# A change to a kernel

A Trainium2 kernel in raw Bass. Each change is traced through the code before it is run; then its result is given, and at the end why.

## The inputs

From the reference program:

~~~python
D_MODEL = 1024
BATCH = 1
SEQ = 256
DEPTH = 2
N_MIXERS = 2
N_REC_LAYERS = (DEPTH + 1) // 2
N_ATT_LAYERS = DEPTH // 2
EPS = 1e-6
D_RNN = D_MODEL
RG_BLOCKS = 4
RG_BW = D_RNN // RG_BLOCKS
CONV_W = 4
RG_C = 8.0
H_ATT = 16
D_QK = 64
D_V = 64
D_LAT = 128
H_IDX = 8
D_IDX = 64
TOPK_MAX = 256
Q_BLOCK = 128
ATT_SCALE = D_QK ** -0.5
IDX_W_SCALE = (H_IDX ** -0.5) * (D_IDX ** -0.5)
ATT_IN_SPLITS = [H_ATT * D_QK,
                 H_ATT * D_QK + D_LAT,
                 H_ATT * D_QK + D_LAT + H_IDX * D_IDX,
                 H_ATT * D_QK + D_LAT + H_IDX * D_IDX + D_IDX]
ATT_IN_DIM = ATT_IN_SPLITS[-1] + H_IDX
NUM_BUCKETS = 32
MAX_DISTANCE = 128
MAX_EXACT = NUM_BUCKETS // 2
D_FF = 4 * D_MODEL
DEPTH_2 = 1
GRID_W = 64
CTX_LEN = 256
D_BRANCH = D_MODEL // 2
NA_HEAD_DIM = 64
NA_HEADS = D_BRANCH // NA_HEAD_DIM
WIN_ROWS = 8
WIN_COLS = 16
Q_COLS = 16
BAND_COLS = min(Q_COLS + WIN_COLS, GRID_W)
SHORT_CONV_W = 3
CONF_CONV_W = 31
N_BRANCH = 3
NEG_INF = -1e30
def setup_inputs(seed=0):
    out = dict(first_inputs(seed))
    for name, value in second_inputs(seed + 1).items():
        if name != "x":
            out[name + "_2"] = value
    return out
def setup_inputs(seed=0):
    import zlib
    import numpy as np
    out = dict(_drawn_inputs(seed))
    spreads = {}
    factors = {'rec_b_a': 8.0,
     'rec_b_x': 8.0,
     'att_kv_norm_g': 7.488,
     'ctx_2': 2.742,
     'q_norm_g_2': 8.0,
     'k_norm_g_2': 8.0,
     'rpb_2': 52.912,
     'conv_conf_b_2': 8.0,
     'ln_conf_g_2': 5.851,
     'ln_conf_b_2': 25.811}
    for name, (base, spread) in spreads.items():
        noise = np.random.default_rng([zlib.crc32(name.encode()), seed]).standard_normal(out[name].shape)
        drawn = base * np.exp(spread * noise) if base else spread * noise
        out[name] = __import__('jax').numpy.asarray(drawn.astype(out[name].dtype))
    for name, factor in factors.items():
        out[name] = (out[name] * factor).astype(out[name].dtype)
    return out
~~~

## The kernel

This version passes the check below. Parts that the changes do not touch are left out, as marked.

~~~python
import math
import numpy as np
import concourse.bass as bass
from concourse import mybir
ACT = mybir.ActivationFunctionType
ALU = mybir.AluOpType
AX = mybir.AxisListType
F32 = mybir.dt.float32
F32R = mybir.dt.float32r
D = 1024
T = 256
EPS = 1e-6
FF = 4096
NEG = -1e30
NRAW = 5
NW = 6
AHEAD_H = 5
AHEAD_L = 4
XR_WHOLE = (0, 1, 4, 5, 6, 7)
VEC_COLS = (
    ("mix0", 8), ("mlp0", 8), ("mix1", 8), ("mlp1", 8), ("fin", 8),
    ("conv_w", 32), ("conv_b", 8), ("b_a", 8), ("b_x", 8), ("lam", 8),
    ("kvg", 1), ("g2", 8), ("b_ada", 24), ("qg", 1), ("kg", 1),
    ("short_w", 12), ("conf_w", 124), ("conf_b", 4), ("ln_g", 4), ("ln_b", 4),
)
CON_COLS = (("ident", 128), ("causal", 384), ("window", 64), ("sel", 2),
            ("i1024", 2), ("i128", 2), ("i512", 2), ("bucket", 384))
KEPT = 584
def columns(cols):
    at, n = {}, 0
    for name, c in cols:
        at[name] = (n, n + c)
        n += c
    return at, n
class Engine:
    def __init__(self, sem):
        self.sem, self.n, self.ops, self.known = sem, 0, [], {}
    def __call__(self, fn, *after, inc=True):
        waits = wanted(after, self.known)
        for sem, value, seen in waits:
            for s, v in seen.items():
                if self.known.get(s, 0) < v:
                    self.known[s] = v
        self.ops.append(([(s, v) for s, v, _ in waits], fn, inc))
        if not inc:
            return None
# ... lines 47 to 50 left out
    def play(self, engine):
        for waits, fn, inc in self.ops:
            for sem, value in waits:
                engine.wait_ge(sem, value)
            ins = fn(engine)
            if inc:
                ins.then_inc(self.sem, 1)
def wanted(after, known):
    best = {}
    todo = list(after)
    while todo:
        tok = todo.pop()
        if tok is None:
            continue
# ... lines 65 to 75 left out
class Ring:
    def __init__(self, items):
        self.items, self.i = [x if isinstance(x, Buf) else Buf(x) for x in items], -1
    def next(self):
        for _ in self.items:
            self.i = (self.i + 1) % len(self.items)
            b = self.items[self.i]
            if not b.busy:
                b.busy = True
                return b
        raise AssertionError("every buffer is in use")
    def held(self):
        return all(b.busy for b in self.items)
class Buf:
    def __init__(self, t):
        self.t, self.free, self.busy = t, (), False
    def done(self, *toks):
        self.free, self.busy = toks, False
# ... lines 94 to 96 left out
):
    semaphores = []
    def sem(name):
        semaphores.append(nc.alloc_semaphore(name))
        return semaphores[-1]
    PE, A, V, G = (Engine(sem(n)) for n in ("s_pe", "s_act", "s_dve", "s_pool"))
    SP = Engine(sem("s_sp"))
    VC, NVEC = columns(VEC_COLS)
    CC, NCON = columns(CON_COLS)
    top = [16512]
    END = 229344
    def place(name, shape, dt=F32, at=None):
# ... lines 109 to 112 left out
        if at is None:
            off = top[0]
            top[0] += size
        else:
            off = at[0]
            at[0] += size
        assert off + size <= END, (name, off + size - END)
        return nc.alloc_sbuf_tensor_at(name, list(shape), dt, offset=off)
    CON = place("sb_con", [128, KEPT])
    assert CC["bucket"][0] == KEPT
    VEC = place("sb_vec", [128, NVEC])
    RAW = [place(f"raw{i}", [128, 2048]) for i in range(NRAW)]
    WH = [place(f"wh{i}", [128, 1024], F32R) for i in range(NW)]
    WL = [place(f"wl{i}", [128, 1024], F32R) for i in range(NW)]
    X = place("x", [128, 8, 256])
    XH = place("xh", [128, 8, 256], F32R)
    XL = place("xl", [128, 8, 256], F32R)
    RS = place("rs", [128, 256])
    SQA = place("sqa", [128, 256])
    SQB = [place(f"sqb{i}", [128, 256]) for i in range(2)]
    SQX = place("sqx", [128, 256])
    TMP = Ring([place(f"tmp{i}", [128, 256]) for i in range(4)])
    NEGH = place("negh", [128, 32])
    TINY = place("tiny", [128, 64])
    ADA = place("ada", [128, 24])
    ADC = place("adc", [128, 16])
    SMALL = place("small", [128, 128])
    GX, GC, G0, LNH = (place(n, [128, 8]) for n in ("gx", "gc", "g0", "lnh"))
    HALF = top[0]
    top[0] += 16384
    ARENA = top[0]
    def vc(name, i=0, n=1):
        lo = VC[name][0] + i
        return VEC[:, lo:lo + n]
    def cc(name):
        return CON[:, CC[name][0]:CC[name][1]]
    ident = cc("ident")
    PSUM = [nc.alloc_psum_tensor(f"ps{i}", [128, 512], F32) for i in range(6)]
    PAIR = nc.alloc_psum_tensor("ps67", [128, 1024], F32)
    MAIN = Ring(PSUM[0:4])
    AUX = [Buf(p) for p in PSUM[4:6] + [PAIR[:, 0:512], PAIR[:, 512:1024]]]
    def act(out, in_, func, *after, scale=1.0, bias=0.0, accum=None):
        return A(lambda e: e.activation(out, in_, func, bias=bias, scale=scale, accum_out=accum), *after)
    def copy(out, in_, *after, scale=1.0):
        return A(lambda e: e.activation(out, in_, ACT.Copy, scale=scale), *after)
    def tt(out, a, b, op, *after, eng=V):
        return eng(lambda e: e.tensor_tensor(out, a, b, op=op), *after)
    def ts(out, a, s1, op0, *after, s2=None, op1=None, eng=V):
        if op1 is None:
            return eng(lambda e: e.tensor_scalar(out, a, s1, None, op0=op0), *after)
        return eng(lambda e: e.tensor_scalar(out, a, s1, s2, op0=op0, op1=op1), *after)
    def stt(out, a, s, b, op0, op1, *after, accum=None):
        return V(lambda e: e.scalar_tensor_tensor(out, a, s, b, op0=op0, op1=op1, accum_out=accum), *after)
    def mm(out, lhsT, rhs, *after, start=True, stop=True, inc=None):
        return PE(lambda e: e.matmul(out, lhsT, rhs, start=start, stop=stop), *after,
                  inc=stop if inc is None else inc)
    def transpose(out, in_, *after, inc=True):
        return PE(lambda e: e.matmul(out, in_, ident, is_transpose=True), *after, inc=inc)
    def f32(ap):
        return ap.bitcast(F32)
    dma_n = {}
    def dma(out, in_, s, *after, eng=SP):
        eng(lambda e: e.dma_start(out, in_).then_inc(s, 16), *after, inc=False)
        dma_n[s] = dma_n.get(s, 0) + 16
        return (s, dma_n[s], {**eng.known, s: dma_n[s]})
# ... lines 178 to 180 left out
    def pair(names, w, k0, c0, cols=256, nk=8):
        src = w[k0:k0 + nk * 128, c0:c0 + cols].rearrange("(k p) c -> p k c", p=128)
        n = nk * cols
        ci = len(chunks)
        chunks.append(([(slice(0, n), nk, src)], len(names)))
        for j, name in enumerate(names):
            def view(raw, j=j):
                return raw[:, 0:n].rearrange("p (k c) -> p k c", k=nk)[:, :, j * 128:(j + 1) * 128]
            uses.append((name, ci, view))
    def plan():
        for j in range(2):
            pair([f"xr{j}"], rec_w_in, 0, 1024 + j * 128, cols=128)
        for j in (5, 6, 7):
            pair([f"xr{2 * j - 8}", f"xr{2 * j - 7}"], rec_w_in, 0, j * 256)
        for j in range(4):
            pair([f"gate{2 * j}", f"gate{2 * j + 1}"], rec_w_in, 0, j * 256)
# ... lines 197 to 203 left out
        for j in range(2):
            src = w_in2[:, 1024 + j * 256:1280 + j * 256].rearrange("(k p) c -> p k c", p=128)
            chunks.append(([(slice(0, 2048), 8, src)], 2))
            for u in range(2):
                uses.append((f"v2.{j}.{u}", len(chunks) - 1, lambda raw, u=u: raw[:, u * 1024:(u + 1) * 1024]
                             .rearrange("p (k c) -> p k c", k=4)))
        for j in range(2):
# ... lines 211 to 220 left out
        for i, w in ((1, w_out_b), (0, w_out_a), (2, w_out_c)):
            for j in range(4):
                pair([f"m{i}.{2 * j}", f"m{i}.{2 * j + 1}"], w_in2, 0, 5632 + i * 1024 + j * 256)
                src = w[:, j * 256:(j + 1) * 256].rearrange("(k p) c -> p k c", p=128)
                chunks.append(([(slice(0, 1024), 4, src)], 1))
                uses.append((f"out{i}.{j}", len(chunks) - 1,
                             lambda raw: raw[:, 0:1024].rearrange("p (k c) -> p k c", k=4)))
        for j in range(4):
            pair([f"fo{2 * j}", f"fo{2 * j + 1}"], w_o2, 0, j * 256)
    def plan_mlp(l):
        for j in range(16):
            pair([f"up{l}.{2 * j}", f"up{l}.{2 * j + 1}"], mlp_up[l], 0, j * 256)
        for j in range(4):
            for k in range(4):
                pair([f"dn{l}.{2 * j}.{k}", f"dn{l}.{2 * j + 1}.{k}"], mlp_down[l], k * 1024, j * 256)
    def plan_att():
        src = att_w_in[:, 1536:1736].rearrange("(k p) c -> p k c", p=128)
        ci = len(chunks)
        chunks.append(([(slice(0, 1600), 8, src)], 2))
        def view(raw, lo, hi):
            return raw[:, 0:1600].rearrange("p (k c) -> p k c", k=8)[:, :, lo:hi]
        uses.append(("qi3", ci, lambda raw: view(raw, 0, 128)))
        uses.append(("kw", ci, lambda raw: view(raw, 128, 200)))
        pair(["c", "qi0"], att_w_in, 0, 1024)
        pair(["qi1", "qi2"], att_w_in, 0, 1280)
        ci = len(chunks)
        chunks.append(([(slice(0, 2048), 2, att_kv.rearrange("p (c k) -> p c k", c=2))], 2))
        for j, name in enumerate(("uk", "uv")):
            uses.append((name, ci, lambda raw, j=j: raw[:, j * 1024:(j + 1) * 1024].rearrange(
                "p (k c) -> p k c", k=8)))
        for j in range(4):
# ... lines 252 to 255 left out
    WHOLE = {f"xr{f}" for f in XR_WHOLE}
    split = [u for u in uses if u[0] not in WHOLE]
    whole = [u for u in uses if u[0] in WHOLE]
    class Stream:
        def __init__(self):
            self.loaded, self.highs, self.lows, self.taken = 0, 0, 0, 0
            self.tok = [None] * len(chunks)
            self.left = [c[1] for c in chunks]
            self.readers = [[] for _ in chunks]
            self.w = Ring(list(zip(WH, WL)))
            self.tiles = {}
        def load(self, limit=None):
            while self.loaded < (len(chunks) if limit is None else limit):
                c = self.loaded
                prev = c - NRAW
                if prev >= 0 and self.left[prev]:
                    return
                after = self.readers[prev] if prev >= 0 else ()
                s = s_raw[c % NRAW]
                for sl, nk, src in chunks[c][0]:
                    dst = RAW[c % NRAW][:, sl].rearrange("p (k c) -> p k c", k=nk)
                    self.tok[c] = dma(dst, src, s, after)
                self.loaded += 1
        def used(self, c, *toks):
            self.readers[c].extend(toks)
            self.left[c] -= 1
            self.load()
        def high(self):
            name, c, view = split[self.highs]
            assert c < self.loaded
            b = self.w.next()
            b.raw = view(RAW[c % NRAW])
            nk, cols = b.raw.shape[1], b.raw.shape[2]
            b.H, b.L = (x[:, 0:nk * cols].rearrange("p (k c) -> p k c", k=nk) for x in b.t)
            b.th = copy(b.H, b.raw, self.tok[c], b.free)
            self.tiles[self.highs] = b
            self.highs += 1
        def low(self):
            b = self.tiles[self.lows]
            b.tl = tt(b.L, b.raw, f32(b.H), ALU.subtract, b.th, b.free)
            self.used(split[self.lows][1], b.th, b.tl)
            self.lows += 1
        def take(self, name):
            i = self.taken
            assert split[i][0] == name, (split[i][0], name)
            ahead_h = min(AHEAD_H, 1 + i // 2)
            ahead_l = min(AHEAD_L, ahead_h)
            while self.highs < min(i + ahead_h + 1, len(split)):
                if self.highs > i and self.w.held():
                    break
                self.high()
                if self.lows < min(i + ahead_l + 1, self.highs - 1):
                    self.low()
            while self.lows < min(i + ahead_l + 1, self.highs):
                self.low()
            self.taken += 1
            return self.tiles.pop(i)
        def take_whole(self, name):
            n, c, view = whole.pop(0)
            assert n == name, (n, name)
            return view(RAW[c % NRAW]), self.tok[c], c
# ... lines 317 to 327 left out
    RIW = place("riw", [128, 4, 2, 2, 256], at=[HALF])
    s_ri = [sem(f"s_ri{n}") for n in range(4)]
    t_ri = []
    for n in range(4):
        for m, w in enumerate((rec_w_a, rec_w_x)):
            t = dma(RIW[:, n, m], w[n].rearrange("(j p) i -> p j i", p=128), s_ri[n])
        t_ri.append(t)
        if n == 1:
            ws.load(5)
    ws.load()
    t_negh = G(lambda e: e.memset(NEGH[:], -0.5))
    def tile_mm(out, w, xh, xl, xth, xtl, order=range(8), free=(), start=True, stop=True, keep=False, first=0):
        n = len(order)
        tok = None
        for i, k in enumerate(order):
            wi = first + i
            mm(out, w.H[:, wi], xh[:, k], w.th, xth[k], free, start=start and i == 0, stop=False)
            mm(out, w.H[:, wi], xl[:, k], xtl[k], start=False, stop=False)
            tok = mm(out, w.L[:, wi], xh[:, k], w.tl, start=False, stop=stop and i == n - 1, inc=i == n - 1)
        if not keep:
            w.done(tok)
        return tok
    state = {"sqa": (), "sqb": [(), ()], "rs": (), "rs2": (), "tiny": (), "rstok": ()}
    VAR, RST = TINY[:, 0:2], TINY[:, 2:4]
    class Rms:
        def __init__(self, squared=False, dst=None):
            self.t_acc, self.t_last, self.phase, self.squared, self.dst = None, None, 0, squared, dst
            self.tok = self.tok2 = None
        def add(self, t, src, tok):
            if t == 0:
                self.t_acc = act(SQA[:], src, ACT.Square, tok, state["sqa"])
                return
            b = SQB[t % 2]
            ts_ = act(b[:], src, ACT.Square, tok, state["sqb"][t % 2])
            if t < 7:
                self.t_acc = tt(SQA[:], SQA[:], b[:], ALU.add, ts_, self.t_acc)
                state["sqb"][t % 2] = self.t_acc
            else:
                self.t_last = ts_
        def step(self):
            self.phase += 1
            if self.phase == 1:
                p = AUX[0]
                inv = cc("i1024")
                for b in range(2):
                    o = p.t[:, 2 * b:2 * b + 2]
                    mm(o, SQA[:, b * 128:(b + 1) * 128], inv, self.t_acc, t_con, p.free, start=True, stop=False)
                    tok = mm(o, SQB[1][:, b * 128:(b + 1) * 128], inv, self.t_last, start=False, stop=True)
                state["sqa"] = tok
                state["sqb"][1] = tok
                tv = ts(VAR, p.t[:, 0:4:2], EPS, ALU.add, tok, state["tiny"])
                p.done(tv)
                self.t_rst = tt(RST, VAR, NEGH[:, 0:2], ALU.pow, tv, t_negh, state["rstok"], eng=G)
                state["tiny"] = self.t_rst
            elif self.phase == 2:
                p = AUX[1]
                for b in range(2):
                    tok = mm(p.t[:, b * 128:(b + 1) * 128], RST[:, b:b + 1].to_broadcast([128, 128]), ident,
                             self.t_rst, p.free, t_con)
                state["rstok"] = tok
                if self.squared:
                    self.tok2 = act(RS[:], p.t[:, 0:256], ACT.Square, tok, state["rs"])
                    p.done(self.tok2)
                elif self.dst is not None:
                    self.tok = copy(self.dst[:], p.t[:, 0:256], tok)
                    p.done(self.tok)
                else:
                    self.tok = copy(RS[:], p.t[:, 0:256], tok, state["rs"])
                    p.done(self.tok)
        @property
        def ready(self):
            return self.phase >= 2
# ... lines 400 to 402 left out
    def scale_split(t, gain):
        xth[t] = copy(XH[:, t], X[:, t], xt[t], x_free[0], t_in, scale=gain)
        xtl[t] = stt(XL[:, t], X[:, t], gain, f32(XH[:, t]), ALU.mult, ALU.subtract, xth[t], x_free[0])
    def add_to_x(t, src, tok, rms, gain):
        xt[t] = tt(X[:, t], X[:, t], src, ALU.add, tok, xt[t], xth[t], xtl[t])
        scale_split(t, gain)
        rms.add(t, X[:, t], xt[t])
        return xt[t]
    s_out = sem("s_out")
    ov = outT.rearrange("(t p) n -> p t n", p=128)
    def out_tile(t):
        dma(ov[:, t], X[:, t], s_out, xt[t])
    def run(n, mmf, evac, rms, need_rs=True):
        pend = []
        for i in range(n):
            pend.append((i, mmf(i)))
            if rms and not rms.ready:
                rms.step()
            if not need_rs or rms is None or rms.ready:
                for p in pend:
                    evac(*p)
                pend = []
        assert not pend
    at = [ARENA]
    XRP = place("xrp", [128, 8, 260], at=at)
    XC = place("xc", [128, 8, 256], at=at)
    YH = place("yh", [128, 8, 256], F32R, at=at)
    YL = place("yl", [128, 8, 256], F32R, at=at)
    GL = place("gl", [128, 8, 256], at=at)
    RR = place("rr", [128, 8, 256], at=at)
    II = place("ii", [128, 8, 256], at=at)
    XG = GL
    TH = XRP[:, :, 0:256]
    t_pad = G(lambda e: e.memset(XRP[:, :, 0:3], 0.0))
    rms = Rms()
    xgt = [None] * 8
    for t in range(8):
        xgt[t] = ts(XG[:, t], X[:, t], vc("mix0", t), ALU.mult, t_x[t // 2], t_in)
        rms.add(t, X[:, t], xt[t])
    for t in range(8):
        xth[t] = copy(XH[:, t], XG[:, t], xgt[t])
        xtl[t] = tt(XL[:, t], XG[:, t], f32(XH[:, t]), ALU.subtract, xth[t])
    S = [SMALL[:, 8 * i:8 * i + 8] for i in range(11)]
    lam = vc("lam", 0, 8)
    cneg, cpos, t_c = S[9], S[10], [None]
    rate = [
        lambda q: stt(S[0], lam, -1.0, lam, ALU.mult, ALU.max, t_in),
        lambda q: act(S[1], S[0], ACT.Exp, q, scale=-1.0),
        lambda q: ts(S[2], S[1], 2.0, ALU.add, q),
        lambda q: V(lambda e: e.reciprocal(S[3], S[2]), q),
        lambda q: tt(S[4], S[1], S[3], ALU.mult, q),
        lambda q: tt(S[5], S[4], S[4], ALU.mult, q),
        lambda q: ts(S[6], S[5], 1.0 / 13, ALU.mult, q),
    ] + [
        lambda q, n=n: stt(S[6], S[6], 1.0 / n, S[5], ALU.add, ALU.mult, q) for n in (11, 9, 7, 5, 3)
    ] + [
        lambda q: stt(S[6], S[6], 1.0, S[4], ALU.add, ALU.mult, q),
        lambda q: ts(S[7], lam, -1.0, ALU.mult, q, s2=0.0, op1=ALU.max),
        lambda q: stt(S[8], S[6], 2.0, S[7], ALU.mult, ALU.add, q),
        lambda q: ts(S[9], S[8], -8.0, ALU.mult, q),
        lambda q: ts(S[10], S[8], 8.0, ALU.mult, q),
    ]
    def decay_rate(n=1):
        for _ in range(min(n, len(rate))):
            t_c[0] = rate.pop(0)(t_c[0])
    ct = [None] * 8
    def xr_mm(f, between=None):
        b = MAIN.next()
        o = b.t[:, 0:256]
        if f in XR_WHOLE:
            w, tw, c = ws.take_whole(f"xr{f}")
            for k in range(8):
                if k == 4 and between:
                    between()
                tok = mm(o, w[:, k], XG[:, k], tw, xgt[k], b.free, start=k == 0, stop=k == 7)
            ws.used(c, tok)
            return b, tok
        w = ws.take(f"xr{f}")
        if between:
            tile_mm(o, w, XH, XL, xth, xtl, order=range(4), free=b.free, stop=False, keep=True)
            between()
            return b, tile_mm(o, w, XH, XL, xth, xtl, order=range(4, 8), start=False, first=4)
        return b, tile_mm(o, w, XH, XL, xth, xtl, free=b.free)
    t_xr = [None] * 8
    def xr_evac(f, bt):
        b, tok = bt
        q = tt(XRP[:, f, 3:259], b.t[:, 0:256], RS[:], ALU.mult, tok, rms.tok)
        b.done(q)
        state["rs"] = q
        t_xr[f] = q, act(XC[:, f], XRP[:, f, 0:256], ACT.Identity, q, t_pad, scale=vc("conv_w", f), bias=vc("conv_b", f))
    def taps(f):
        q = t_xr[f]
        for k in range(1, 4):
            q = stt(XC[:, f], XRP[:, f, k:k + 256], vc("conv_w", 8 * k + f), XC[:, f], ALU.mult, ALU.add, q)
            decay_rate(2)
        ct[f] = q
    gt = [None] * 8
    gate_bank = {}
    def gate_mm(f):
        w, b = ws.take(f"gate{f}"), MAIN.next()
        tok = tile_mm(b.t[:, 0:256], w, XH, XL, xth, xtl, free=b.free)
        if f == 7:
            x_free[0] = tok
        gate_bank[f] = b, tok
    def gate_evac(f):
        b, tok = gate_bank.pop(f)
        q = tt(GL[:, f], b.t[:, 0:256], RS[:], ALU.mult, tok)
        b.done(q)
        state["rs"] = q
        gt[f] = q
    it, rt, thk, xct = [None] * 8, [None] * 8, [None] * 8, [None] * 8
    ri_banks = Ring([AUX[2], AUX[3], AUX[0], AUX[1]])
    def block_gates(n):
        for t in (2 * n, 2 * n + 1):
            for m in range(2):
                b = ri_banks.next()
                for j in range(2):
                    k = 2 * n + j
                    tok = mm(b.t[:, 0:256], RIW[:, n, m, j, 128 * (t % 2):128 * (t % 2) + 128], XC[:, k], t_ri[n],
                             ct[k], b.free, start=j == 0, stop=j == 1)
                dst, bias = (RR, "b_a") if m == 0 else (II, "b_x")
                q = act(dst[:, t], b.t[:, 0:256], ACT.Sigmoid, tok, bias=vc(bias, t))
                b.done(q)
                if m == 0:
                    rt[t] = q
                else:
                    it[t] = q
        xct[2 * n] = xct[2 * n + 1] = tok
        for t in (2 * n, 2 * n + 1):
            thk[t] = act(TH[:, t], RR[:, t], ACT.Tanh, rt[t], t_c[0], ct[t], scale=cpos[:, t:t + 1])
    def input_gate(n):
        for t in (2 * n, 2 * n + 1):
            it[t] = tt(II[:, t], II[:, t], XC[:, t], ALU.mult, it[t], ct[t])
    q_a, q_v, q_s = {}, {}, {}
    yth, ytl = [None] * 8, [None] * 8
    def decay(tiles):
        def squared(t):
            b = TMP.next()
            q = act(b.t[:], RR[:, t], ACT.Square, q_a[t], b.free)
            q_v[t] = stt(TH[:, t], b.t[:], 1.0, TH[:, t], ALU.add, ALU.mult, q, thk[t])
            b.done(q_v[t])
        for n, t in enumerate(tiles):
            q_a[t] = act(RR[:, t], RR[:, t], ACT.Exp, thk[t], scale=cneg[:, t:t + 1])
            if n:
                squared(tiles[n - 1])
        squared(tiles[-1])
    def scan(tiles):
        def run_(t):
            q_s[t] = V(lambda e: e.tensor_tensor_scan(XC[:, t], RR[:, t], II[:, t], 0.0, op0=ALU.mult, op1=ALU.add),
                       q_u[t], q_a[t], it[t], xct[t])
        for n, t in enumerate(tiles):
            q = act(TH[:, t], TH[:, t], ACT.Sqrt, q_v[t])
            q_u[t] = tt(II[:, t], II[:, t], TH[:, t], ALU.mult, q, it[t])
            if n:
                run_(tiles[n - 1])
        run_(tiles[-1])
    def gelu(t):
        q_g[t] = act(GL[:, t], GL[:, t], ACT.Gelu_apprx_tanh, gt[t])
    def gated(tiles):
        def low_part(t):
            ytl[t] = tt(YL[:, t], GL[:, t], f32(YH[:, t]), ALU.subtract, yth[t])
        for n, t in enumerate(tiles):
            q = tt(GL[:, t], XC[:, t], GL[:, t], ALU.mult, q_s[t], q_g[t])
            yth[t] = copy(YH[:, t], GL[:, t], q)
            if n:
                low_part(tiles[n - 1])
        low_part(tiles[-1])
    q_u, q_g = {}, {}
    xr = [xr_mm(0), xr_mm(1)]
    rms.step()
    xr.append(xr_mm(2, rms.step))
    xr_evac(0, xr[0])
    xr.append(xr_mm(3))
    for f in range(8):
        if f < 7:
            xr_evac(f + 1, xr[f + 1])
        taps(f)
        if f < 4:
            xr.append(xr_mm(f + 4))
        if f in (2, 4, 6, 7):
            block_gates(max(f - 2, 0) // 2 if f < 7 else 3)
        if f in (4, 6):
            input_gate(f // 2 - 2)
        if f == 5:
            gate_mm(0)
    gate_evac(0)
    input_gate(2)
    gate_mm(1)
    input_gate(3)
    decay(range(8))
    gate_mm(2)
    gate_evac(1)
    gate_mm(3)
    scan(range(8))
    gate_evac(2)
    gate_mm(4)
    gate_evac(3)
    for t in range(4):
        gelu(t)
    gate_mm(5)
    gate_evac(4)
    gated((0, 1, 2, 3))
    gate_mm(6)
    gate_evac(5)
    gelu(4)
    gelu(5)
    gate_mm(7)
    gated((4, 5))
    gate_evac(6)
    gate_evac(7)
    gelu(6)
    gelu(7)
    gated((6, 7))
    at = [HALF]
    CB = place("cb", [128, 2, 1024], at=at)
    at_a = at[0]
    EB = place("eb", [16, 384], at=at)
    RB = place("rb", [32, 16], at=at)
    BUCKET = place("bucket", [32, 384], at=at)
    e_dram = nc.dram_tensor("e_scratch", (16, 128, 256), F32, kind="Internal").ap()
# ... lines 623 to 625 left out
    t_cb = dma(CB[:].rearrange("p a b -> p (a b)"), bass.AP(cond.tensor, 0, [[0, 128], [1, 2048]]), s_cb, xct)
    rms = Rms(squared=True)
    def ro_mm(f):
        w, b = ws.take(f"ro{f}"), MAIN.next()
        n = 0
        for k in range(8):
            mm(b.t[:, 0:256], w.H[:, k], YH[:, k], w.th, yth[k], b.free, start=n == 0, stop=False)
            mm(b.t[:, 0:256], w.H[:, k], YL[:, k], ytl[k], start=False, stop=False)
            n += 1
            tok = mm(b.t[:, 0:256], w.L[:, k], YH[:, k], w.tl, start=False, stop=n == 8)
        w.done(tok)
        return b, tok
    def ro_evac(f, bt):
        b, tok = bt
        b.done(add_to_x(f, b.t[:, 0:256], tok, rms, vc("mlp0", f)))
    run(8, ro_mm, ro_evac, None)
    q = mm(AUX[2].t[0:16, 0:384], RB[:], BUCKET[:], t_rb, AUX[2].free)
# ... lines 643 to 646 left out
    def mlp(l, rms, finish):
        at = [ARENA]
        HH = place(f"hh{l}", [128, 32, 256], F32R, at=at)
        HL = place(f"hl{l}", [128, 32, 256], F32R, at=at)
        hth, htl = [None] * 32, [None] * 32
        last = [None]
        def up_mm(f):
            w, b = ws.take(f"up{l}.{f}"), MAIN.next()
            last[0] = tile_mm(b.t[:, 0:256], w, XH, XL, xth, xtl, free=b.free)
            return b, last[0]
        def up_evac(f, bt):
            b, tok = bt
            r, s = TMP.next(), TMP.next()
            q = act(r.t[:], b.t[:, 0:256], ACT.Relu, tok, r.free)
            b.done(q)
            hth[f] = act(HH[:, f], r.t[:], ACT.Square, q)
            sq = act(s.t[:], r.t[:], ACT.Square, q, s.free)
            r.done(hth[f], sq)
            htl[f] = tt(HL[:, f], s.t[:], f32(HH[:, f]), ALU.subtract, sq, hth[f])
# ... lines 666 to 668 left out
            if l == 1:
                context(f)
        run(32, up_mm, up_evac, rms, need_rs=False)
        x_free[0] = last[0]
        for j in range(4):
            bs = [MAIN.next(), MAIN.next()]
            for k in range(4):
                for i in range(2):
# ... lines 677 to 680 left out
                    if k == 3:
                        m = TMP.next()
                        q = tt(m.t[:], b.t[:, 0:256], RS[:], ALU.mult, tok, rms.tok2, m.free)
                        b.done(q)
                        state["rs"] = q
# ... lines 686 to 688 left out
    def attention(rms, rms_next):
        at = [ARENA]
        QI = place("qi", [128, 4, 256], at=at)
        KI = place("ki", [128, 256], at=at)
        WT = place("wt", [128, 256], at=at)
        s_ki = sem("s_ki")
        RT = Ring([place(f"rt{i}", [128, 384], at=at) for i in range(2)])
        at2 = [ARENA]
        SX = Ring([place(f"sx{i}", [128, 384], at=at2) for i in range(3)])
        PT = Ring([place(f"pt{i}", [128, 384], at=at2) for i in range(2)])
        at = [max(at[0], at2[0])]
        SC = place("score", [128, 384], at=at)
        MK = place("mask", [128, 384], at=at)
        C = place("c", [128, 256], at=at)
        CSQ = place("csq", [128, 256], at=at)
        CH = place("ch", [128, 256], F32R, at=at)
        CL = place("cl", [128, 256], F32R, at=at)
        KK = place("kk", [128, 8, 256], at=at)
        VV = place("vv", [128, 2, 1024], at=at)
        at_q = at[0]
        Q = place("q", [128, 8, 256], at=at)
        BM = Ring([place(f"bm{i}", [128, 384], at=at) for i in range(2)])
        OS = Ring([place(f"os{i}", [128, 2, 128], at=at) for i in range(2)])
        OH = place("oh", [128, 8, 256], F32R, at=[at_q])
        OL = place("ol", [128, 8, 256], F32R, at=at)
        BT = place("bt", [128, 16, 256], at=[HALF])
        RQ, CVAR, CRS = TINY[:, 4:6], TINY[:, 6:8], TINY[:, 8:10]
        WI = SMALL[:, 0:16]
        M8 = [SMALL[:, 16 + 8 * i:24 + 8 * i] for i in range(2)]
        MN, SM, RC = (SMALL[:, 32 + 32 * i:64 + 32 * i] for i in range(3))
# ... lines 719 to 723 left out
        def product(name):
            w, b = ws.take(name), MAIN.next()
            tok = tile_mm(b.t[:, 0:256], w, XH, XL, xth, xtl, free=b.free)
            return b, tok
        def qi_evac(j, bt):
            b, tok = bt
            qit[j] = copy(QI[:, j], b.t[:, 0:256], tok)
            b.done(qit[j])
        def kw_mm():
            w, b = ws.take("kw"), MAIN.next()
            return b, tile_mm(b.t[0:72, 0:256], w, XH, XL, xth, xtl, free=b.free)
        def kw_evac(bt):
            b, tok = bt
            q = tt(KI[0:64, :], b.t[0:64, 0:256], RS[0:64, :], ALU.mult, tok, rms.tok)
            kit[0] = (q, dma(KI[64:128, :], KI[0:64, :], s_ki, q, eng=A))
            q = copy(WT[64:72, :], b.t[64:72, 0:256], tok)
            b.done(kit[0][0], q)
            return q
        def wi_flip(tok):
            p = AUX[2]
            for blk in range(2):
                wit[0] = PE(lambda e, blk=blk: e.matmul(
                    p.t[:, 8 * blk:8 * blk + 8], WT[64:72, blk * 128:blk * 128 + 128], ident[64:72, 64:72],
                    is_transpose=True), tok, p.free)
            q = stt(RQ, RST, 8 ** -0.5 * 64 ** -0.5, RST, ALU.mult, ALU.mult, rms.t_rst)
            state["rstok"] = (state["rstok"], q)
            for blk in range(2):
# ... lines 751 to 754 left out
        def c_evac(bt):
            b, tok = bt
            q = tt(C[:], b.t[:, 0:256], RS[:], ALU.mult, tok)
            b.done(q)
            return act(CSQ[:], C[:], ACT.Square, q)
        def c_norm1(tok):
            p = AUX[0]
            for blk in range(2):
                q = mm(p.t[:, 2 * blk:2 * blk + 2], CSQ[:, blk * 128:blk * 128 + 128], cc("i128"), tok, p.free)
            q = ts(CVAR, p.t[:, 0:4:2], EPS, ALU.add, q)
            p.done(q)
            return tt(CRS, CVAR, NEGH[:, 0:2], ALU.pow, q, eng=G)
        def c_norm2(tok):
            p = AUX[1]
            for blk in range(2):
                q = mm(p.t[:, blk * 128:blk * 128 + 128], CRS[:, blk:blk + 1].to_broadcast([128, 128]), ident,
                       tok, p.free)
            q = stt(C[:], p.t[:, 0:256], vc("kvg"), C[:], ALU.mult, ALU.mult, q)
            p.done(q)
            h = copy(CH[:], C[:], q)
            return h, tt(CL[:], C[:], f32(CH[:]), ALU.subtract, h)
        def score(j):
            for hh in range(2):
# ... lines 778 to 783 left out
                r = RT.next()
                q = act(r.t[:], b.t[:, 0:384], ACT.Relu, tok, r.free)
                b.done(q)
                prev = sct[0]
                base = cc("causal") if prev is None else SC[:]
                for blk, (lo, hi) in enumerate(spans):
                    sct[0] = stt(SC[:, lo:hi], r.t[:, lo:hi], WI[:, 8 * blk + h:8 * blk + h + 1], base[:, lo:hi],
                                 ALU.mult, ALU.add, q, wit[0], prev)
                r.done(sct[0])
        def select():
            q = [sct[0], sct[0]]
            for r in range(8):
                for blk, (lo, hi) in enumerate(spans):
                    q[blk] = V(lambda e, blk=blk, lo=lo, hi=hi: e.max(M8[blk], SC[:, lo:hi]), q[blk])
                for blk, (lo, hi) in enumerate(spans):
                    q[blk] = V(lambda e, blk=blk, lo=lo, hi=hi: e.match_replace(
                        SC[:, lo:hi], M8[blk], SC[:, lo:hi], -3e38), q[blk])
            t = ts(MK[:], SC[:], -2e38, ALU.is_ge, q, s2=-NEG, op1=ALU.mult)
            return stt(MK[:], cc("causal"), -1.0, MK[:], ALU.mult, ALU.max, t)
        b3 = product("qi3")
        rms.step()
        bk = kw_mm()
        rms.step()
        qi_evac(3, b3)
        t_wt = kw_evac(bk)
# ... lines 809 to 824 left out
        for m in range(8):
# ... lines 826 to 829 left out
            tok = mm(o, w.L[:, m], CH[:], w.tl, start=False)
            kkt[m] = copy(KK[:, m], o, tok, scale=-(64 ** -0.5))
            b.done(kkt[m])
            if m == 3:
# ... lines 834 to 838 left out
        for blk in range(2):
            sl = slice(blk * 128, blk * 128 + 128)
            for half in range(2):
# ... lines 842 to 847 left out
                b.done(q)
                vt.append(q)
        w.done(tok)
        qt = [None] * 8
        def q_tile(m):
            b, tok = product(f"q{m}")
            qt[m] = tt(Q[:, m], b.t[:, 0:256], RS[:], ALU.mult, tok)
            b.done(qt[m])
            state["rs"] = qt[m]
            if m == 7:
                x_free[0] = tok
        LB = Ring(AUX[0:2])
        TB, OB = AUX[2], AUX[3]
# ... lines 861 to 863 left out
        def logits(h):
# ... lines 865 to 874 left out
            for blk, (lo, hi) in enumerate(spans):
                mn = MN[:, 2 * h + blk:2 * h + blk + 1]
                t = V(lambda e, lo=lo, hi=hi, mn=mn: e.tensor_tensor_reduce(
                    s.t[:, lo:hi], b.t[:, lo:hi], bm.t[:, lo:hi], 1.0, 3e38, ALU.add, ALU.min, mn),
                    tok, bt[blk], s.free)
                q.append(act(s.t[:, lo:hi], s.t[:, lo:hi], ACT.Exp, t, scale=-1.0, bias=mn,
# ... lines 881 to 884 left out
        def flip(h):
            u = unit[h]
            for i in range(3):
                tok = transpose(TB.t[:, i * 128:(i + 1) * 128], u["s"].t[:, i * 128:(i + 1) * 128], u["exp"], TB.free)
            u["s"].done(tok)
            u["p"] = PT.next()
            u["pt"] = copy(u["p"].t[:], TB.t[:, 0:384], tok, u["p"].free)
            TB.done(u["pt"])
# ... lines 893 to 908 left out
        def outputs(m):
            o, toks = ost[m]
            for blk in range(2):
                tok = transpose(TB.t[:, blk * 128:blk * 128 + 128], o.t[:, blk], toks, TB.free)
            o.done(tok)
            oth[m] = copy(OH[:, m], TB.t[:, 0:256], tok)
            otl[m] = tt(OL[:, m], TB.t[:, 0:256], f32(OH[:, m]), ALU.subtract, oth[m])
            TB.done(otl[m])
        def step(k):
            if k < 16:
                logits(k)
            if 0 <= k - 1 < 16:
                flip(k - 1)
            if 0 <= k - 2 < 16:
                values(k - 2)
            if k >= 4 and k % 2 == 0:
                outputs((k - 4) // 2)
# ... lines 926 to 938 left out
    HCH = place("hch", [128, 8, 256], F32R, at=[HALF])
    HCL = place("hcl", [128, 8, 256], F32R, at=[HALF + 8192])
    CTX = place("ctx", [128, 8, 256], at=[HALF + 8192])
# ... lines 942 to 961 left out
    class Final:
        def __init__(self):
            self.acc, self.last, self.phase = [None, None], [None, None], 0
        def finish(self, t, src, tok):
# ... lines 966 to 977 left out
            return xt[t]
        def step(self):
            self.phase += 1
            if self.phase == 1:
                p = AUX[0]
                for i, acc in enumerate((SQA, SQX)):
                    for b in range(2):
                        o = p.t[:, 4 * i + 2 * b:4 * i + 2 * b + 2]
                        sl = slice(b * 128, b * 128 + 128)
                        mm(o, acc[:, sl], cc("i1024"), self.acc[i], p.free, start=True, stop=False)
                        tok = mm(o, self.last[i][0].t[:, sl], cc("i1024"), self.last[i][1], start=False)
                for b, _ in self.last:
                    b.done(tok)
                q = ts(TINY[:, 16:18], p.t[:, 0:4:2], EPS, ALU.add, tok)
                q = stt(TINY[:, 18:20], TINY[:, 16:18], EPS, p.t[:, 4:8:2], ALU.mult, ALU.add, q)
                p.done(q)
                self.t_pow = tt(TINY[:, 20:24], TINY[:, 16:20], NEGH[:, 0:4], ALU.pow, q, eng=G)
            elif self.phase == 2:
                p = AUX[1]
                for b in range(4):
                    tok = mm(p.t[:, b * 128:(b + 1) * 128], TINY[:, 20 + b:21 + b].to_broadcast([128, 128]), ident,
                             self.t_pow, p.free)
                self.tok = copy(SQX[:], p.t[:, 256:512], tok)
                self.tok1 = copy(RS[:], p.t[:, 0:256], tok, state["rs"])
                p.done(self.tok1)
    def block2(final, context):
        at = [HALF]
        SA = place("sa", [128, 4, 256], at=at)
        SCZ = place("scz", [128, 4, 256], at=at)
        YBL = place("ybl", [128, 4, 256], F32R, at=at)
        at_m = at[0]
        CGT = place("cgt", [128, 2, 256], at=at)
        BY = place("by", [128, 2, 256], at=at)
        at[0] = max(at[0], HALF + 16384)
        CV = place("cv", [128, 4, 258], at=at)
        MACC = place("macc", [128, 8, 256], at=[at_m])
        at_kv = at[0]
        K, KC = (place(n, [128, 4, 256], at=at) for n in ("k2", "kc2"))
        VL, VX = (place(n, [128, 2, 512], at=at) for n in ("v2", "vc2"))
        at2 = [at_kv]
        MH, ML = (place(n, [128, 8, 256], F32R, at=at2) for n in ("mh", "ml"))
        at_q = at[0]
        Q = place("q2", [128, 4, 256], at=at)
        YAH = place("yah", [128, 4, 256], F32R, at=[at_q])
        YAL = place("yal", [128, 4, 256], F32R, at=at)
        YBH = place("ybh", [128, 4, 256], F32R, at=at)
        at_u = at[0]
        UP = place("up2", [128, 4, 286], at=at)
        YCH = place("ych", [128, 4, 256], F32R, at=[at_u])
        at_c = at[0]
        CA = place("ca", [128, 4, 256], at=at)
        YCL = place("ycl", [128, 4, 256], F32R, at=[at_c])
        NB = place("nb", [128, 8 * 384 + 256], at=at)
        at_s = at[0]
        S = Ring([place(f"s2{i}", [128, 512], at=at) for i in range(2)])
        PT = Ring([place(f"pt2{i}", [128, 512], at=at) for i in range(2)])
        RE = place("re", [128, 16, 64], at=[at_s])
        OS = Ring([place(f"os2{i}", [128, 2, 128], at=at) for i in range(2)])
        RSL = SQB[0]
        T2 = Ring(TMP.items + [Buf(place("t2", [128, 256], at=at)), Buf(SQB[1])])
        T2.items[5].free = state["sqb"]
        HV, HR = SMALL[:, 0:16], SMALL[:, 16:32]
        QG = SMALL[:, 32:33]
        MN, SM, RC = (SMALL[:, 40 + 16 * i:56 + 16 * i] for i in range(3))
        LV, LR = TINY[:, 24:26], TINY[:, 26:28]
        class HeadNorm:
            def __init__(self, dst, gain, p, free=()):
                self.dst, self.gain, self.p, self.free = dst, gain, p, free
                self.sq, self.raw, self.tok = [None] * 4, [None] * 4, [None] * 4
            def add(self, f, b, tok):
                o = b.t[:, 0:256]
                self.raw[f] = copy(self.dst[:, f], o, tok, self.free)
                s = T2.next()
                q = act(s.t[:], o, ACT.Square, tok, s.free)
                b.done(q)
                self.sq[f] = (s, q)
            def sums(self, f):
                s, q = self.sq[f]
                for b in range(2):
                    self.t_sum = mm(self.p.t[:, 4 * f + 2 * b:4 * f + 2 * b + 2], s.t[:, b * 128:b * 128 + 128],
                                    cc("sel"), q, self.p.free)
                s.done(self.t_sum)
            def scale(self):
                q = ts(HV, self.p.t[:, 0:16], EPS, ALU.add, self.t_sum, hn["v"])
                self.p.done(q)
                hn["v"] = q = tt(HR, HV, NEGH[:, 0:16], ALU.pow, q, hn["r"], eng=G)
                hn["r"] = self.t_re = V(lambda e: e.tensor_copy(
                    RE[:], HR.unsqueeze(2).to_broadcast([128, 16, 64])), q, hn["re"])
            def apply(self, f):
                p = hnbanks.next()
                for b in range(2):
                    i = 4 * f + 2 * b
                    tok = mm(p.t[:, b * 128:b * 128 + 128], RE[:, i:i + 2].rearrange("p a b -> p (a b)"), ident,
                             self.t_re, p.free)
                hn["re"] = tok
                self.tok[f] = stt(self.dst[:, f], p.t[:, 0:256], self.gain, self.dst[:, f], ALU.mult, ALU.mult,
                                  tok, self.raw[f])
                p.done(self.tok[f])
# ... lines 1076 to 1080 left out
        def product(name, xh=XH, xl=XL, th=xth, tl=xtl, w=None, keep=False):
            w = w or ws.take(name)
            b = MAIN.next()
            return b, tile_mm(b.t[:, 0:256], w, xh, xl, th, tl, free=b.free, keep=keep)
        def modulated(ts_):
            for t in ts_:
                m = T2.next()
                shift = ADA[:, t:t + 1]
                q = stt(m.t[:], X[:, t], GX[:, t:t + 1], SQX[:], ALU.mult, ALU.mult, final.tok, xt[t], t_ada, m.free)
                xth[t] = act(XH[:, t], m.t[:], ACT.Identity, q, x_free[0], bias=shift)
                xtl[t] = stt(XL[:, t], m.t[:], shift, f32(XH[:, t]), ALU.add, ALU.subtract, xth[t], x_free[0])
                m.done(xtl[t])
# ... lines 1093 to 1149 left out
        def window_bias(h):
            nb = NB[:, h * 384:(h + 1) * 384].rearrange("p (u c) -> p u c", u=6)
            nbt[h] = stt(nb, nb, -1.0, cc("window").unsqueeze(1).to_broadcast([128, 6, 64]), ALU.mult, ALU.add, t_nb, t_con)
        LB = Ring(AUX[0:2])
        TB, OB = AUX[2], AUX[3]
# ... lines 1155 to 1157 left out
        def prenorm(n):
            xt[n] = stt(X[:, n], X[:, n], vc("fin", n), RS[:], ALU.mult, ALU.mult, final.tok1, xt[n], xth[n], xtl[n])
# ... lines 1160 to 1176 left out
        def flip(i):
            u = unit[i]
            for j in range(4):
                tok = transpose(TB.t[:, j * 128:(j + 1) * 128], u["s"].t[:, j * 128:(j + 1) * 128], u["exp"], TB.free)
            u["s"].done(tok)
            p = u["p"] = PT.next()
            u["pt"] = copy(p.t[:], TB.t, tok, p.free, hn["re"])
            TB.done(u["pt"])
# ... lines 1185 to 1199 left out
        def outputs(m):
            o, toks = ost[m]
            b = MAIN.next()
            for blk in range(2):
                tok = transpose(b.t[:, blk * 128:blk * 128 + 128], o.t[:, blk], toks, b.free)
            o.done(tok)
            y = T2.next()
            q = tt(y.t[:], b.t[:, 0:256], SA[:, m], ALU.mult, tok, sat[m], y.free)
            b.done(q)
            yath[m] = copy(YAH[:, m], y.t[:], q, scale=0.5)
            yatl[m] = stt(YAL[:, m], y.t[:], 0.5, f32(YAH[:, m]), ALU.mult, ALU.subtract, yath[m])
            y.done(yatl[m])
# ... lines 1212 to 1226 left out
        CONV = (3, 0, 3, 3, 4)
        taps = [(t, j) for pr in (0, 2) for j in range(31) for t in (pr, pr + 1)]
        def convolve(n):
            for _ in range(min(n, len(taps))):
                t, j = taps[0]
                if upt[t] is None:
                    return
                taps.pop(0)
                w = vc("conf_w", 4 * j + t)
                if j == 0:
                    cat[t] = ts(CA[:, t], UP[:, t, 0:256], w, ALU.mult, upt[t], s2=vc("conf_b", t), op1=ALU.add)
                else:
                    cat[t] = stt(CA[:, t], UP[:, t, j:j + 256], w, CA[:, t], ALU.mult, ALU.add, cat[t])
        def twice_sigmoid_times(dst, zb, ztok, other, *after):
            t = T2.next()
            q = act(t.t[:], zb.t[:, 0:256], ACT.Tanh, ztok, t.free, scale=0.5)
            q = stt(dst, t.t[:], 1.0, other, ALU.add, ALU.mult, q, *after)
            t.done(q)
            return q
# ... lines 1246 to 1417 left out
    w_dram = nc.dram_tensor("w_scratch", (120, 64, 64), F32, kind="Internal").ap()
# ... lines 1419 to 1422 left out
    AW = Ring([place(f"aw{i}", [128, 1024], at=at) for i in range(2)])
    s_aw = [sem(f"s_aw{i}") for i in range(2)]
    ada_bufs, ada_toks = [], {"junk": AUX[2].free, "next": 0}
    def ada_load():
        n = ada_toks["next"]
        ada_toks["next"] += 1
        b = AW.next()
        b.load = dma(b.t[:], w_adaT[n * 128:(n + 1) * 128, :], s_aw[n % 2], b.free, t_e)
        ada_bufs.append(b)
# ... lines 1432 to 1463 left out
        rms = Rms(squared=True)
# ... lines 1465 to 1478 left out
        def _(e):
            SP.play(e)
            e.wait_ge(s_out, dma_n[s_out])
        @block.tensor
        def _(e):
            PE.play(e)
        @block.scalar
        def _(e):
            A.play(e)
        @block.vector
        def _(e):
            V.play(e)
        @block.gpsimd
        def _(e):
            G.play(e)
def t5_bucket(dist):
    n = np.maximum(dist, 0)
    nf = np.maximum(n, 1).astype(np.float32)
    large = 16 + (np.log(nf / np.float32(16)) / np.float32(math.log(8.0)) * np.float32(16)).astype(np.int32)
    return np.where(n < 16, n, np.minimum(large, 31))
# ... lines 1499 to 1501 left out
    def put(name, a):
        con[:a.shape[0], CC[name][0]:CC[name][1]] = a
# ... lines 1504 to 1519 left out
    def cols(a):
        return a.reshape(-1, 128).T
    def twice(a):
        return np.concatenate([a, a]).reshape(128, 1)
    def taps(a):
        return np.concatenate([cols(r) for r in a], 1)
# ... lines 1526 to 1546 left out
def kernel(**inputs):
# ... lines 1548 to 1551 left out
    for name, a in layout(inputs).items():
        a = np.ascontiguousarray(a)
        arrays[f"in_{name}_dram"] = a
        args.append(nc.dram_tensor(f"in_{name}_dram", a.shape, mybir.dt.from_np(a.dtype), kind="ExternalInput").ap())
    args.append(nc.dram_tensor("out_0_dram", (1024, 256), F32, kind="ExternalOutput").ap())
# ... lines 1557 to 1560 left out
~~~

## The check

Each version is built for the chip and then run in the instruction-level simulator with its race detector on. The run must end, and the outputs must be finite and agree with the reference within bounds. A version can fail by a data race, a semaphore race, a deadlock, NaN or inf, wrong values, a read of memory that it has not written, or a refusal by the build. The simulator fills memory that was never written with NaN and refuses most reads of bytes that still belong to an earlier tile. The race detector takes semaphore waits and drains, with what follows from them, as order. Queue order serves between TensorE's matmuls and transposes, except in the row-tile case below; on another engine it does not order a compute instruction's write after an earlier compute instruction's read, whatever the distance. It also counts as data races, when nothing orders them, two engines on one PSUM bank and 32-partition quadrant, reads included; two matmuls from different row tiles of one tiling mode into one bank and quadrant; and two Pool instructions in which different Q7 cores both read or both write the same 16 partitions, the cores being counted from each operand's start partition. A wait on an engine's compute instruction covers its earlier compute instructions. Most reads of SBUF or PSUM bytes last written under another tensor's name are refused, padding included.

## Change 1, to the kernel above

~~~diff
--- before.py
+++ after.py
@@ -16,7 +16,7 @@
 NW = 6
 AHEAD_H = 5
 AHEAD_L = 4
-XR_WHOLE = (0, 1, 4, 5, 6, 7)
+XR_WHOLE = range(8)
 VEC_COLS = (
     ("mix0", 8), ("mlp0", 8), ("mix1", 8), ("mlp1", 8), ("fin", 8),
     ("conv_w", 32), ("conv_b", 8), ("b_a", 8), ("b_x", 8), ("lam", 8),
@@ -439,12 +439,12 @@
     for t in range(8):
         xgt[t] = ts(XG[:, t], X[:, t], vc("mix0", t), ALU.mult, t_x[t // 2], t_in)
         rms.add(t, X[:, t], xt[t])
-    for t in range(8):
+    def xg_split(t):
         xth[t] = copy(XH[:, t], XG[:, t], xgt[t])
         xtl[t] = tt(XL[:, t], XG[:, t], f32(XH[:, t]), ALU.subtract, xth[t])
     S = [SMALL[:, 8 * i:8 * i + 8] for i in range(11)]
     lam = vc("lam", 0, 8)
-    cneg, cpos, t_c = S[9], S[10], [None]
+    cneg, cpos, t_c = S[9], S[10], None
     rate = [
         lambda q: stt(S[0], lam, -1.0, lam, ALU.mult, ALU.max, t_in),
         lambda q: act(S[1], S[0], ACT.Exp, q, scale=-1.0),
@@ -462,9 +462,8 @@
         lambda q: ts(S[9], S[8], -8.0, ALU.mult, q),
         lambda q: ts(S[10], S[8], 8.0, ALU.mult, q),
     ]
-    def decay_rate(n=1):
-        for _ in range(min(n, len(rate))):
-            t_c[0] = rate.pop(0)(t_c[0])
+    for part in rate:
+        t_c = part(t_c)
     ct = [None] * 8
     def xr_mm(f, between=None):
         b = MAIN.next()
@@ -494,7 +493,6 @@
         q = t_xr[f]
         for k in range(1, 4):
             q = stt(XC[:, f], XRP[:, f, k:k + 256], vc("conv_w", 8 * k + f), XC[:, f], ALU.mult, ALU.add, q)
-            decay_rate(2)
         ct[f] = q
     gt = [None] * 8
     gate_bank = {}
@@ -529,7 +527,7 @@
                     it[t] = q
         xct[2 * n] = xct[2 * n + 1] = tok
         for t in (2 * n, 2 * n + 1):
-            thk[t] = act(TH[:, t], RR[:, t], ACT.Tanh, rt[t], t_c[0], ct[t], scale=cpos[:, t:t + 1])
+            thk[t] = act(TH[:, t], RR[:, t], ACT.Tanh, rt[t], t_c, ct[t], scale=cpos[:, t:t + 1])
     def input_gate(n):
         for t in (2 * n, 2 * n + 1):
             it[t] = tt(II[:, t], II[:, t], XC[:, t], ALU.mult, it[t], ct[t])
@@ -568,32 +566,39 @@
                 low_part(tiles[n - 1])
         low_part(tiles[-1])
     q_u, q_g = {}, {}
-    xr = [xr_mm(0), xr_mm(1)]
+    xr = [xr_mm(0)]
     rms.step()
-    xr.append(xr_mm(2, rms.step))
+    xr.append(xr_mm(1, rms.step))
+    xr.append(xr_mm(2))
     xr_evac(0, xr[0])
     xr.append(xr_mm(3))
     for f in range(8):
         if f < 7:
             xr_evac(f + 1, xr[f + 1])
         taps(f)
+        xg_split(f)
+        if f in (1, 2):
+            block_gates(f - 1)
         if f < 4:
             xr.append(xr_mm(f + 4))
-        if f in (2, 4, 6, 7):
-            block_gates(max(f - 2, 0) // 2 if f < 7 else 3)
-        if f in (4, 6):
-            input_gate(f // 2 - 2)
-        if f == 5:
-            gate_mm(0)
+        if f in (3, 4):
+            input_gate(f - 3)
+        if f == 4:
+            decay(range(4))
+        if f == 6:
+            scan(range(4))
+    gate_mm(0)
+    block_gates(2)
     gate_evac(0)
     input_gate(2)
+    block_gates(3)
     gate_mm(1)
     input_gate(3)
-    decay(range(8))
+    decay(range(4, 8))
     gate_mm(2)
     gate_evac(1)
     gate_mm(3)
-    scan(range(8))
+    scan(range(4, 8))
     gate_evac(2)
     gate_mm(4)
     gate_evac(3)
~~~

### Trace

1. Hunks, in order.
 - `XR_WHOLE = range(8)`: xr2 and xr3 leave `split` and join `whole`. This touches RAW slots, WH/WL and the `take` order.
 - `xg_split(t)`: the XH/XL split of XG becomes a per-tile function.
 - `t_c` becomes a plain token. The whole `rate` chain (SMALL columns 0 to 87) is issued before the first xr product, and `decay_rate` goes, with its call in `taps`.
 - `block_gates` passes `t_c` in place of `t_c[0]`.
 - Driver: xr_mm(1) now carries the second `rms.step`. `xg_split(f)` follows `taps(f)`. `block_gates(0)` and `(1)` run at f = 1 and 2, `input_gate(0)` and `(1)` at f = 3 and 4, `decay(range(4))` at 4, `scan(range(4))` at 6. After the loop come gate_mm(0), block_gates(2), block_gates(3), decay(4..7) and scan(4..7). These touch AUX, MAIN, XRP/TH, XC, RR and II.

2. Weight stream. Does the order of `whole` match the calls? `plan` makes chunks 0 (xr0), 1 (xr1), 2 (xr2, xr3), 3 (xr4, xr5), 4 (xr6, xr7), and the calls run 0,1,2,3,4..7, so `assert n == name` holds. `left` for chunk 2 is 2, and two `ws.used(c, tok)` calls clear it. The first `take` is gate0 with i = 0: `ahead_h` = 1, so gate0 and gate1 of chunk 5 are split. Chunk 5 was loaded by `self.load()` inside the `used` call of xr0, with xr0's reader as its wait. `assert c < self.loaded` holds.

3. Does the whole branch with `between` break an accumulation? xr_mm(1) issues k = 0..3 into MAIN bank 1, then phase 2 of `rms.step` writes AUX[1], which is another bank, and then k = 4..7. By the Trainium skill's PSUM page, `first_mm` clears bits only in the output's own bank, so the open group keeps its sum. Phase 1 ran after xr_mm(0), so `self.t_rst` exists. `rms.tok` exists before `xr_evac(0, xr[0])`. fp32 weights against fp32 XG are operands of one dtype.

4. MAIN holds four banks. xr0, xr1, xr2 take 0, 1, 2; evac(0) frees 0; xr3 takes 3. At f = 0 evac(1) frees 1 and xr4 takes 0. At f = 1 evac(2) frees 2 and xr5 takes 1. At f = 2 evac(3) frees 3 and xr6 takes 2. At f = 3 evac(4) frees 0 and xr7 takes 3. At f = 6 evac(7) frees the last. `next` always finds a free bank.

5. Rate chain. Every element takes the previous token, starting from `t_in`, and the last token goes to `t_c`. `block_gates` closes over `t_c` after its final assignment. The Tanh waits on it, and cneg (S[9]) precedes S[10] in the same V chain. This closes.

6. XH/XL. Does a gate product read a tile before its split? All eight `xg_split` calls run inside the loop, and gate_mm(0) comes after it, with `xth[k]` and `xtl[k]` as waits. `gate_evac(f)` overwrites GL, which is XG. It waits on the gate product's token, which covers the earlier xr products on the tensor queue and, through `xth` and `xtl`, the splits. This closes.

7. `block_gates` early calls. The lines are `for j in range(2): k = 2 * n + j` and `mm(b.t[:, 0:256], RIW[...], XC[:, k], t_ri[n], ct[k], b.free, ...)`. Are both `ct[2n]` and `ct[2n+1]` set when it is called?
 - f = 1, n = 0: tiles 0 and 1. `taps(0)` and `taps(1)` have run, so both tokens exist.
 - f = 2, n = 1: tiles 2 and 3. `taps(2)` has just set ct[2]. `taps(3)` is called only in trip f = 3, so ct[3] is still None from `ct = [None] * 8`.
 In `wanted`, `if tok is None: continue` drops it, and no wait is made. Before the change block 1 was called at f = 4.

8. Does another wait order the read of XC[:, 3]? At f = 2 `xr_evac(3)` has issued on ScalarE the Identity activation that first writes XC[:, 3]; its token is in t_xr[3] only. The matmul's waits are t_ri[1], ct[2] for k = 2, and b.free. The four banks AUX[2], AUX[3], AUX[0], AUX[1] were last freed by the sigmoids of block 0, issued on ScalarE at f = 1, before that Identity, so they do not cover it. ct[2] comes from the vector chain of tile 2, which waits on t_xr[2], also earlier than tile 3's Identity. Nothing orders the tensor read after that write.

9. The other side: `taps(3)` writes XC[:, 3] three times on VectorE at f = 3, waiting first on t_xr[3] and then on its own chain. No wait on block 1's matmuls is among these. So TensorE reads XC[:, 3] while VectorE may be rewriting it, unordered both ways. The Trainium skill's overview says engines synchronise only through semaphores. `xct[3]` is used later by `scan`, too late to guard this.

10. TH aliases XRP: `TH = XRP[:, :, 0:256]`. At f = 2 `thk[3] = act(TH[:, 3], RR[:, 3], ACT.Tanh, rt[3], t_c, ct[3], ...)` also loses its wait. It overwrites columns 0 to 255 of XRP[:, 3], which `taps(3)` reads at `XRP[:, f, k:k + 256]`. `taps(3)` waits on t_xr[3], an activation earlier in the ScalarE queue, and not on the Tanh. This is a second unordered pair. In values, the gates of tiles 2 and 3 would use a tile before its taps, and the convolution of tile 3 could take tanh values.

11. Remaining places. `input_gate(1)` at f = 4 has ct[3] by then. `decay(range(4))` has thk[0..3]. `scan(range(4))` at f = 6 waits xct, q_a, it and q_u, and q_u is defined before the loop. block_gates(2) and (3) come after all the taps, so ct[4..7] exist. None of these adds a fault.

12. Weighing. The unordered accesses on XC[:, 3] and XRP[:, 3] exist on every schedule, since the missing token is fixed when the program is emitted. The matmul might also catch XC[:, 3] before its first write, which would be an unwritten read, and values would differ too, but those depend on timing or come later. The forecast is a data race in block 1's gates.

Verdict before the run: it fails with a data race (chance of passing: 3 in 100).

### Result

The version failed with a data race.

~~~text
RaceCondition: Single-core race (core 0)
WRITE(xc_91) without proper synchronization with prior op READ(xc_91) which is PE instruction #64, but this WRITE is only synchronized with PE instructions through #54.
Prior Instruction I-633 :  PE Matmult out=[dt.float32@ps67_set:[[1024, 128], [1, 256]]] in=[dt.float32@xc_91_set+768:[[2048, 128], [1, 256]], dt.float32@riw_89_set+1280:[[4096, 128], [1, 128]]] start_tensor_calc=False stop_tensor_calc=True tile_size=(128, 128) tile_position=(0, 0)  update:S[s_pe]++1
Current Instruction I-8016 : ACT Activation wait:S[s_dve]>=43 out=[dt.float32@xc_91_set+768:[[2048, 128], [1, 256]]] in=[dt.float32@xrp_90_set+780:[[2080, 128], [1, 256]], dt.float32@sb_vec_50_set+75:[[287, 128], [1, 1]], dt.float32@sb_vec_50_set+43:[[287, 128], [1, 1]], 0] func=ActivationFunctionType.Identity  update:S[s_act]++1
~~~

## Trying a fix

Step 8 found this pair: PE #64 reads XC[:, 3] (+768) with block 1's weights at RIW+1280, while I-8016 is tile 3's Identity write. `block_gates(1)` at f = 2 must move to f = 3, after `taps(3)` sets ct[3]; this also closes steps 9 and 10.

~~~diff
--- before.py
+++ after.py
@@ -578,6 +578,6 @@
         taps(f)
         xg_split(f)
-        if f in (1, 2):
-            block_gates(f - 1)
+        if f in (1, 3):
+            block_gates(f // 2)
         if f < 4:
             xr.append(xr_mm(f + 4))
~~~

At f = 3 both ct[2] and ct[3] exist, so the matmuls wait for the final taps and the Tanh no longer overwrites XRP early. `input_gate(1)` and `decay(range(4))` still come later, at f = 4. AUX banks keep their rotation and MAIN is untouched. The remaining risk is a fault that the race hid in the early scan of tiles 0 to 3; its printed waits look complete, so a pass is likely. Chance of passing: 90 in 100.

The patched version passed the check.

The pass confirms that block 1's products, input gating and decay run in order without a race in the simulator; the patched version was not run on a chip. The patch cures the fault and keeps the change, giving up only block 1's start before `taps(3)`. "must move to f = 3" is too strong: f = 4 would serve too, since `block_gates` stands ahead of `input_gate` and `decay` in that trip.

## Why change 1 failed

The deciding rule comes from the code (a None token makes no wait) and the Trainium skill's overview (engines synchronise only through semaphores). Before the change, block 1 was issued only after `taps(3)`, so each of its tokens was a real wait. A chip would be exposed too: TensorE could read the tile before its convolution is finished (not run).

The trace in hindsight. The forecast of the trace was right, and steps 7 and 8 decided it. The result settles which side the detector reports: the Identity write of step 8, not the later taps of step 9. The second pair, in step 10 (the Tanh of tile 3 against `taps(3)`), is not in the message. The patched version lacks it, because its Tanh waits on a set `ct[3]`. The skipping of None rests on printed lines of `wanted`, part of which is left out.

To carry over. When a call that reads tokens from a list pre-filled with None is moved earlier in an unrolled loop, check for each index it touches that the producing call has already run, because a None token here is silently no wait.
